# A change to a kernel

A Trainium2 kernel in Tile. Each change is traced through the code before it is run; then its result is given, and at the end why.

## The inputs

From the reference program:

~~~python
D_MODEL = 1024
BATCH = 1
SEQ = 512
DEPTH = 2
N_MIXERS = 2
N_HEADS = 4
QK_DIM = D_MODEL // (2 * N_HEADS)
V_DIM = D_MODEL // N_HEADS
CHUNK = 128
GATE_CAP = 15.0
CONV_WIDTH = 3
D_FF = 4 * D_MODEL
EPS = 1e-6
N_MLSTM_LAYERS = (DEPTH + 1) // 2
N_CONV_LAYERS = DEPTH // 2
QK_COLS = N_HEADS * QK_DIM
MLSTM_IN = 2 * QK_COLS + 2 * D_MODEL + 2 * N_HEADS
CONV_IN = 3 * D_MODEL
kernel_name = "hybrid_mlstm_shortconv_sqrelu"
_drawn_inputs = setup_inputs
def setup_inputs(seed: int = 0) -> dict:
    key = jax.random.key(seed)
    ks = jax.random.split(key, 12)
    f32 = jnp.float32
    x = jax.random.normal(ks[0], (BATCH, SEQ, D_MODEL), f32)
    norm_g = 1.0 + 0.05 * jax.random.normal(ks[1], (DEPTH, 4, D_MODEL), f32)
    w_in_mlstm = jax.random.normal(ks[2], (N_MLSTM_LAYERS, D_MODEL, MLSTM_IN), f32) * D_MODEL ** -0.5
    i_bias = -3.0 + 0.1 * jax.random.normal(ks[3], (N_MLSTM_LAYERS, N_HEADS), f32)
    f_bias = (jnp.linspace(3.0, 6.0, N_HEADS, dtype=f32)[None, :]
              + 0.1 * jax.random.normal(ks[4], (N_MLSTM_LAYERS, N_HEADS), f32))
    b_gates_mlstm = jnp.concatenate([i_bias, f_bias], axis=-1)
    g_hnorm = 1.0 + 0.05 * jax.random.normal(ks[5], (N_MLSTM_LAYERS, D_MODEL), f32)
    w_out_mlstm = jax.random.normal(ks[6], (N_MLSTM_LAYERS, D_MODEL, D_MODEL), f32) * D_MODEL ** -0.5
    w_in_conv = jax.random.normal(ks[7], (N_CONV_LAYERS, D_MODEL, CONV_IN), f32) * D_MODEL ** -0.5
    w_conv = jax.random.normal(ks[8], (N_CONV_LAYERS, CONV_WIDTH, D_MODEL), f32) * CONV_WIDTH ** -0.5
    w_out_conv = jax.random.normal(ks[9], (N_CONV_LAYERS, D_MODEL, D_MODEL), f32) * D_MODEL ** -0.5
    w_mlp_up = jax.random.normal(ks[10], (DEPTH, D_MODEL, D_FF), f32) * D_MODEL ** -0.5
    w_mlp_down = jax.random.normal(ks[11], (DEPTH, D_FF, D_MODEL), f32) * D_FF ** -0.5
    return {"x": x, "norm_g": norm_g, "w_in_mlstm": w_in_mlstm, "b_gates_mlstm": b_gates_mlstm,
            "g_hnorm": g_hnorm, "w_out_mlstm": w_out_mlstm, "w_in_conv": w_in_conv,
            "w_conv": w_conv, "w_out_conv": w_out_conv, "w_mlp_up": w_mlp_up,
            "w_mlp_down": w_mlp_down}
def setup_inputs(seed=0):
    import zlib
    import numpy as np
    out = dict(_drawn_inputs(seed))
    spreads = {}
    factors = {}
    for name, (base, spread) in spreads.items():
        noise = np.random.default_rng([zlib.crc32(name.encode()), seed]).standard_normal(out[name].shape)
        drawn = base * np.exp(spread * noise) if base else spread * noise
        out[name] = __import__('jax').numpy.asarray(drawn.astype(out[name].dtype))
    for name, factor in factors.items():
        out[name] = (out[name] * factor).astype(out[name].dtype)
    return out
~~~

## The kernel

This version passes the check below. Lines that stand in the diff are not repeated here, as marked.

~~~python
from contextlib import ExitStack
import concourse.bass as bass
import concourse.tile as tile
from concourse import mybir
from concourse.masks import make_identity
from concourse._compat import with_exitstack
F32 = mybir.dt.float32
F32R = mybir.dt.float32r
BF16 = mybir.dt.bfloat16
AF = mybir.ActivationFunctionType
ALU = mybir.AluOpType
P = 128
D = 1024
S = 512
NT = S // P
KO = D // P
H = 4
DK = 128
DV = 256
VA = DV + 1
QK = H * DK
FF = 4 * D
G = 4
# ... lines 24 to 35 stand in the diff
    tc: tile.TileContext,
    x: bass.AP,
    norm_g: bass.AP,
    w_in_mlstm: bass.AP,
    b_gates: bass.AP,
    g_hnorm: bass.AP,
    w_out_mlstm: bass.AP,
    w_in_conv: bass.AP,
    w_conv: bass.AP,
    w_out_conv: bass.AP,
    w_up: bass.AP,
    w_dn: bass.AP,
    out: bass.AP,
):
    nc = tc.nc
    x2, out2 = x[0], out[0]
# ... lines 52 to 57 stand in the diff
        return psum("pu", 4)
    def pd():
        return psum("pd", 2)
    def pt():
        return psum("pt", 2)
    def half_kb(dtype=F32, n=512):
        return big.tile([P, n], dtype, tag="t2", name="t2", bufs=NT2)
    def split(dst_hi, dst_lo, src):
        hi = nc.scalar.copy(dst_hi, src)
        lo = nc.vector.tensor_tensor(
# ... lines 68 to 92 stand in the diff
                step(BLOCK * (t1 - t0) / NT / 4)
# ... lines 94 to 100 stand in the diff
    queue = []
    def put_off(us, fn):
        queue.append([us, fn])
    def step(us):
        for item in queue:
            item[0] -= us
        while queue and queue[0][0] <= 0:
            queue.pop(0)[1]()
    def flush(n=0):
        while len(queue) > n:
            queue.pop(0)[1]()
    def proj_T_many(sources, xT, then, pb):
        n = min(pb, len(sources))
        ws = [cols_piece(*src) for src in sources[:n]]
        os = [pu() if i < 4 else pd() for i in range(n)]
        for t0, t1 in STEPS:
            flush(NT - t1)
            for i in range(n):
                proj_T(os[i], ws[i], xT, t0, t1)
                if t1 == NT:
                    then(i, os[i])
        for i in range(n, len(sources)):
            w = cols_piece(*sources[i])
            o = pu()
            proj_T(o, w, xT, 0, NT)
            then(i, o)
    ident = const.tile([P, P], F32, name="ident")
    make_identity(nc, ident)
    mhalf = const.tile([P, 2], F32, name="mhalf")
    nc.vector.memset(mhalf, -0.5)
    def gain(i, k):
        g = const.tile([P, D], F32, tag="gain", name="gain", bufs=2)
        nc.sync.dma_start(g, norm_g[i, k].partition_broadcast(P))
        return g
    def small(n=1):
        return const.tile([P, n], F32, tag="small", name="small", bufs=16)
    def rstd_of(ms, n=2):
        r = small()
        nc.vector.scalar_tensor_tensor(
            out=r, in0=ms[:, 0:1], scalar=EPS, in1=ms[:, 1:2], op0=ALU.add, op1=ALU.add
        )
        for i in range(2, n):
            nc.vector.tensor_tensor(out=r, in0=r, in1=ms[:, i : i + 1], op=ALU.add)
# ... lines 144 to 163 stand in the diff
        ms = small(2)
        for hf, hs in enumerate(halves()):
            part_ms(xt[:, hs], ms, hf)
        r = rstd_of(ms)
        xns = []
        for hs, gh in zip(halves(), g if isinstance(g, list) else [g[:, hs] for hs in halves()]):
            xn = half_kb()
            ins = nc.vector.scalar_tensor_tensor(
                out=xn, in0=xt[:, hs], scalar=r, in1=gh, op0=ALU.mult, op1=ALU.mult
            )
            xns.append(xn)
        def turn():
            for q, xn in enumerate(xns):
                tp = pt()
                for k in range(4):
# ... lines 179 to 187 stand in the diff
        put_off(late, turn)
    def add_normed(yg, ms, xt, store):
        r = rstd_of(ms, len(yg))
        for hs, y in yg:
            nc.vector.scalar_tensor_tensor(
                out=xt[:, hs], in0=y, scalar=r, in1=xt[:, hs], op0=ALU.mult, op1=ALU.add
# ... lines 194 to 203 stand in the diff
        parts = [halves() for _ in range(NT)]
        if ends:
            parts[NT - 1] = halves()[:1] + halves(4)[2:]
        ygs = [[] for _ in range(NT)]
        mss = [None] * NT
        def ks(o, t, cs, k0, k1):
            hf, c0 = divmod(cs.start, 512)
            n = cs.stop - cs.start
            for k in range(k0, k1):
# ... lines 213 to 219 stand in the diff
                )
        def done(o, t, cs):
            n = cs.stop - cs.start
            step(BLOCK * n / 512)
            i = len(ygs[t])
            if i == 0:
                mss[t] = small(len(parts[t]))
            yg = half_kb(n=n)
            ygs[t].append((cs, yg))
            last = i == len(parts[t]) - 1
            o = o[:, 0:n]
            if accs is None:
                part_ms(o, mss[t], i)
                nc.vector.tensor_tensor(out=yg, in0=o, in1=g[:, cs], op=ALU.mult)
            else:
                y = accs[t][:, cs]
                nc.vector.tensor_tensor(out=y, in0=y, in1=o, op=ALU.add)
                part_ms(y, mss[t], i)
                eng = nc.vector if ends and t == NT - 1 else nc.gpsimd
                eng.tensor_tensor(out=yg, in0=y, in1=g[:, cs], op=ALU.mult)
            if last:
                tail(t, ygs[t], mss[t])
        for hf in range(2):
            ws[hf] = [
                piece(
                    wm[r0 + 2 * i * P : r0 + 2 * (i + 1) * P, halves()[hf]].rearrange(
                        "(k p) m -> p k m", p=P
                    ),
                    2,
                )
                for i in range(4)
            ]
            os = [pd() for _ in range(2)]
            first = KO - 2 if hf == 0 else 0
            for t in range(2):
                ks(os[t], t, parts[t][hf], 0, first)
            for t in range(2):
                ks(os[t], t, parts[t][hf], first, KO)
                done(os[t], t, parts[t][hf])
        for t in range(2, NT):
            for cs in parts[t]:
                o = pd()
# ... lines 262 to 271 stand in the diff
        return wi[2 * i * P : 2 * (i + 1) * P, c0 : c0 + 512].rearrange("(k p) m -> p k m", p=P)
    def v_half(hf, ws, before, after):
        for t in range(NT):
            before(t)
            o = pu()
            for ko in range(KO):
                if ko % 2 == 0:
# ... lines 279 to 291 stand in the diff
            )
            after(t)
    grow = const.tile([1, D], F32, tag="gain", name="grow", bufs=2)
# ... lines 295 to 303 stand in the diff
    gps = [pu() for _ in range(2)]
    for hs, o in zip(halves(), gps):
        nc.tensor.matmul(o, ones, grow[:, hs], start=True, stop=True)
    normed, turn = pre_norm(0, xs[0], gps, xT, None)
    with tc.issue_after(normed):
        ws = [halved(raws[0], 2)]
    hi, lo = turn()
    def next_x(t):
        if t + 1 < NT:
            if t > 0:
                load_x(t + 1)
            pre_norm(t + 1, xs[t + 1], g0, xT, 2.6)
    with tc.issue_after(hi), tc.issue_after(lo):
        ws.append(halved(raws[1], 2))
        for hs, o in zip(halves(), gps):
            nc.scalar.copy(g0[:, hs], o)
# ... lines 320 to 326 stand in the diff
            graw,
# ... lines 328 to 334 stand in the diff
            gw[:, :, 32 * e : 32 * e + H],
            gw[:, :, 64 + 32 * e : 64 + 32 * e + H],
            graw[:, :, e * H : (e + 1) * H],
        )
    bg = const.tile([P, 1], F32, name="bg")
    nc.gpsimd.memset(bg, 0.0)
    bcol = b_gates[0].rearrange("(n one) -> n one", one=1)
    later(nc.sync.dma_start(bg[0:H, :], bcol[0:H]))
    later(nc.sync.dma_start(bg[32 : 32 + H, :], bcol[H : 2 * H]))
    bgc = const.tile([P, 1], F32, name="bgc")
    later(
        nc.vector.tensor_scalar(out=bgc, in0=bg, scalar1=1.0 / CAP, scalar2=None, op0=ALU.mult)
    )
    qT = [None] * H
    kT = [None] * H
    qk = [None] * H
    gp = pd()
    for ko in range(KO):
        for part in range(2):
# ... lines 354 to 367 stand in the diff
            nc.vector.tensor_copy(qk[h][:, 0, :], o)
            qT[h] = qk[h][:, 0, :]
    qkw = []
    def qk_blocks(i0, i1):
        for i in range(i0, i1):
            while len(qkw) < min(2 * H, i + 3):
                h, q = len(qkw) // 2, len(qkw) % 2
                qkw.append(cols_piece(wi, (0 if q else QK) + h * DK))
            o = pu()
# ... lines 377 to 388 stand in the diff
    nc.vector.tensor_tensor(out=glow, in0=gp[0:GR, :], in1=glow, op=ALU.add)
    nc.scalar.activation(th, glow, AF.Tanh, bias=bgc[0:GR], scale=1.0 / CAP)
    thi, thf = th[0:H, :], th[32:GR, :]
    e, u, lnu, nb = rows(), rows(), rows(), rows()
    nc.scalar.activation(e, thf, AF.Exp, scale=-CAP)
    nc.vector.tensor_scalar(out=u, in0=e, scalar1=1.0, scalar2=None, op0=ALU.add)
    nc.scalar.activation(lnu, u, AF.Ln)
    nc.vector.tensor_scalar(out=u, in0=u, scalar1=1.0, scalar2=None, op0=ALU.subtract)
    nc.vector.reciprocal(u, u)
    nc.vector.tensor_tensor(out=e, in0=e, in1=u, op=ALU.mult)
    nc.vector.tensor_tensor(out=lnu, in0=lnu, in1=e, op=ALU.mult)
    reset = rows()
    nc.gpsimd.memset(reset, 1.0)
    nc.gpsimd.memset(reset.rearrange("h (c l) -> h c l", l=P)[:, :, 0:1], 0.0)
    nc.vector.tensor_tensor_scan(nb, reset, lnu, 0.0, op0=ALU.mult, op1=ALU.add)
    T1 = half_kb()
    nc.gpsimd.memset(T1, 0.0)
    a = T1[0:H, :]
    nc.vector.scalar_tensor_tensor(
        out=a, in0=thi, scalar=CAP, in1=nb, op0=ALU.mult, op1=ALU.add
    )
    M = rows()
    mprev = const.tile([H, NT + 1], F32, name="mprev")
    nc.gpsimd.memset(mprev, 0.0)
    for c in range(NT):
        cs = slice(c * P, (c + 1) * P)
        nc.vector.tensor_tensor_scan(
            M[:, cs], a[:, cs], a[:, cs], mprev[:, c : c + 1], op0=ALU.max, op1=ALU.max
        )
        last = slice((c + 1) * P - 1, (c + 1) * P)
        nc.vector.tensor_tensor(
            out=mprev[:, c + 1 : c + 2], in0=M[:, last], in1=nb[:, last], op=ALU.subtract
        )
    def by_chunk(r):
        return r.rearrange("h (c l) -> h c l", l=P)
    M3 = by_chunk(M)
    nc.vector.tensor_tensor(
        out=by_chunk(T1[32 : 32 + H, :]),
        in0=mprev[:, 0:NT].unsqueeze(2).broadcast_to([H, NT, P]),
        in1=M3,
        op=ALU.subtract,
    )
    nc.vector.tensor_tensor(out=T1[64 : 64 + H, :], in0=nb, in1=M, op=ALU.subtract)
    nc.vector.tensor_tensor(
        out=by_chunk(T1[96 : 96 + H, :]),
        in0=by_chunk(a),
        in1=M3[:, :, P - 1 : P].broadcast_to([H, NT, P]),
        op=ALU.subtract,
    )
    qk_blocks(1, 4)
    cps = pt()
    for c in range(NT):
        nc.tensor.transpose(cps[:, c * P : (c + 1) * P], T1[:, c * P : (c + 1) * P], ident)
    cp4 = cps.rearrange("p (c q m) -> p c q m", c=NT, q=4)
    acol = const.tile([P, NT, H], F32, name="acol")
    nc.scalar.copy(acol, cp4[:, :, 0, 0:H])
    ecol = const.tile([P, NT, 3, H], F32, name="ecol")
    nc.scalar.activation(ecol, cp4[:, :, 1:4, 0:H], AF.Exp)
    qk_blocks(4, 5)
    lastp = half_kb(n=P)
    nc.gpsimd.tensor_copy(lastp, ident[:, P - 1 : P].to_broadcast([P, P]))
    dps = pt()
    nc.tensor.matmul(dps[:, 0 : NT * H], lastp, ecol[:, :, 0, :], start=True, stop=True)
    dec = const.tile([P, NT, H], F32, name="dec")
    nc.vector.tensor_copy(dec.rearrange("p c h -> p (c h)"), dps[:, 0 : NT * H])
    M2 = big.tile([P, S], F32R, tag="t2", name="M2", bufs=NT2)[0:GR, :]
    nc.gpsimd.memset(M2.bitcast(F32), 0.0)
    split(M2[0:H, :], M2[32:GR, :], M)
    sel = big.tile([P, H, P], F32R, tag="t2", name="sel", bufs=NT2)[0:GR, :, :]
    nc.gpsimd.memset(sel.bitcast(F32), 0.0)
    for h in range(H):
        for p0 in (0, 32):
            nc.vector.tensor_copy(
# ... lines 462 to 468 stand in the diff
        mb = pt()
        nc.tensor.matmul(mb, sel[:, h, :], M2, start=True, stop=True)
        for c in range(NT):
            nc.scalar.activation(
                DT[:, h, c, :],
                mb[:, c * P : (c + 1) * P],
                AF.Exp,
                bias=acol[:, c, h : h + 1],
                scale=-1.0,
            )
        nc.gpsimd.affine_select(
            out=DT[:, h, :, :],
            in_=DT[:, h, :, :],
            compare_op=ALU.is_ge,
            fill=0.0,
            base=0,
            pattern=[[0, NT], [1, P]],
            channel_multiplier=-1,
# ... lines 487 to 496 stand in the diff
        for h in range(H):
            nc.tensor.matmul(
# ... lines 499 to 505 stand in the diff
        )
        if c < NT - 1:
            kp = pd()
# ... lines 509 to 515 stand in the diff
            )
# ... lines 517 to 527 stand in the diff
            else:
                ep = pd()
                nc.tensor.matmul(ep[:, 0:VA], qT[h][:, cs], C[h], start=True, stop=True)
                nc.scalar.mul(comb[c][:, h, :], ep[:, 0:VA], ecol[:, c, 0, h : h + 1])
                nc.vector.tensor_tensor(
                    out=comb[c][:, h, :], in0=comb[c][:, h, :], in1=ip[:, 0:VA], op=ALU.add
                )
# ... lines 535 to 543 stand in the diff
                    nc.vector.scalar_tensor_tensor(
                        out=Cn,
                        in0=C[h],
                        scalar=dec[:, c, h : h + 1],
                        in1=vp[:, 0:VA],
                        op0=ALU.mult,
                        op1=ALU.add,
                    )
                C[h] = Cn
        hs = slice(2 * hf, 2 * hf + 2)
        r = small(2)
        den = comb[c][:, hs, DV:VA].rearrange("p h one -> p (h one)")
        nc.vector.scalar_tensor_tensor(
            out=r, in0=den, scalar=-1.0, in1=ecol[:, c, 1, hs], op0=ALU.mult, op1=ALU.max
        )
        nc.vector.tensor_tensor(out=r, in0=r, in1=den, op=ALU.max)
        nc.vector.reciprocal(r, r)
        ms = small(2)
        for i in range(2):
            nc.scalar.activation(
                junk(DV), comb[c][:, 2 * hf + i, 0:DV], AF.Square, scale=float(DV) ** -0.5,
                accum_out=ms[:, i : i + 1],
            )
        f = small(2)
        nc.vector.tensor_tensor(out=f, in0=r, in1=r, op=ALU.mult)
        nc.vector.tensor_tensor(out=f, in0=f, in1=ms, op=ALU.mult)
        nc.vector.tensor_scalar(out=f, in0=f, scalar1=EPS, scalar2=None, op0=ALU.add)
        nc.gpsimd.tensor_tensor(out=f, in0=f, in1=mhalf, op=ALU.pow)
        nc.vector.tensor_tensor(out=f, in0=f, in1=r, op=ALU.mult)
        for i in range(2):
            hh = comb[c][:, 2 * hf + i, 0:DV]
            nc.vector.tensor_scalar(
                out=hh, in0=hh, scalar1=f[:, i : i + 1], scalar2=None, op0=ALU.mult
            )
    vrow = half_kb(n=P)[0:32, :]
    nc.sync.dma_start(vrow[0:24, :], w_conv[0].rearrange("k (j p) -> (k j) p", p=P))
    nc.sync.dma_start(vrow[24:32, :], g_hnorm[0].rearrange("(j p) -> j p", p=P))
    vps = pt()
# ... lines 582 to 588 stand in the diff
        put_off(late, lambda: gated(j, sg))
    def gated(j, sg):
        h, e0 = j // 2, (j % 2) * P
        tp = pt()
        for c in range(NT):
            nc.tensor.transpose(tp[:, c * P : (c + 1) * P], comb[c][:, h, e0 : e0 + P], ident)
        pr = half_kb()
# ... lines 596 to 603 stand in the diff
            core(t - 1, 0)
    v_half(1, [piece(v_src(1, i), 2) for i in range(4)], lambda t: None, scores_and_core)
    for j in range(KO):
        w = cols_piece(wi, 2 * QK + D + j * P)
        o = pu()
        proj_T(o, w, xT, 0, NT)
# ... lines 610 to 687 stand in the diff
            us["c"] = half_kb()
            nc.scalar.copy(us["c"], o)
        elif what == 1:
            u = half_kb(n=S + 2)
            nc.gpsimd.memset(u[:, 0:2], 0.0)
            nc.vector.tensor_tensor(out=u[:, 2:], in0=o, in1=us["c"], op=ALU.mult)
            y = half_kb()
            nc.vector.tensor_scalar(
                out=y, in0=u[:, 0:S], scalar1=vcol[:, j : j + 1], scalar2=None, op0=ALU.mult
            )
            for k in range(1, 3):
                nc.vector.scalar_tensor_tensor(
                    out=y,
                    in0=u[:, k : k + S],
                    scalar=vcol[:, 8 * k + j : 8 * k + j + 1],
                    in1=y,
                    op0=ALU.mult,
                    op1=ALU.add,
                )
            us["y"] = y
# ... lines 708 to 721 stand in the diff
    "w_conv", "w_out_conv", "w_mlp_up", "w_mlp_down",
]
_OUTS = [((1, 512, 1024), "float32")]
def kernel(**inputs):
    import numpy as _np
    import concourse.bacc as _bacc
    import concourse.tile as _tile
    from concourse import mybir as _mybir
    from concourse.bass_utils import run_bass_kernel_spmd as _run
    nc = _bacc.Bacc("TRN2", target_bir_lowering=False, num_devices=1)
    arrays, args = {}, []
    for name in _INS:
        a = _np.ascontiguousarray(inputs[name])
        arrays[f"in_{name}_dram"] = a
        args.append(nc.dram_tensor(f"in_{name}_dram", a.shape, _mybir.dt.from_np(a.dtype), kind="ExternalInput").ap())
    for i, (shape, dtype) in enumerate(_OUTS):
        dt = _mybir.dt.from_np(_np.dtype(dtype))
        args.append(nc.dram_tensor(f"out_{i}_dram", shape, dt, kind="ExternalOutput").ap())
    with _tile.TileContext(nc) as tc:
        tile_hybrid_trunk(tc, *args)
    r = _run(nc, [arrays], core_ids=[0])
    got = tuple(r.results[0][f"out_{i}_dram"] for i in range(len(_OUTS)))
    return got[0]
~~~

## The check

Each version is built for the chip and then run in the instruction-level simulator with its race detector on. The run must end, and the outputs must be finite and agree with the reference within bounds. A version can fail by a data race, a semaphore race, a deadlock, NaN or inf, wrong values, a read of memory that it has not written, or a refusal by the build. The simulator fills memory that was never written with NaN and refuses most reads of bytes that still belong to an earlier tile. Tile gives a tile its slot at its first write; tiles of one tag take their slots in the order in which the code first writes them, while other ready work may be reordered; a deadlock over slots is found when the kernel is built. The race detector takes semaphore waits and drains, with what follows from them, as order. Queue order serves between TensorE's matmuls and transposes, except in the row-tile case below; on another engine it does not order a compute instruction's write after an earlier compute instruction's read, whatever the distance. It also counts as data races, when nothing orders them, two engines on one PSUM bank and 32-partition quadrant, reads included; two matmuls from different row tiles of one tiling mode into one bank and quadrant; and two Pool instructions in which different Q7 cores both read or both write the same 16 partitions, the cores being counted from each operand's start partition. A wait on an engine's compute instruction covers its earlier compute instructions. Most reads of SBUF or PSUM bytes last written under another tensor's name are refused, padding included.

## Change 1, to the kernel above

~~~diff
--- before.py
+++ after.py
@@ -24,12 +24,14 @@
 CAP = 15.0
 EPS = 1e-6
 STEPS = ((0, 2), (2, 4))
-NRAW = 2
-WSPLIT = 1
-NW = 9
+NU = 15
+NHB = 4
+NRAW = 7
 NT2 = 8
 LATE = 10.4
 BLOCK = 5.2
+PROD = 2.86
+AHEAD = 3
 @with_exitstack
 def tile_hybrid_trunk(
     ctx: ExitStack,
@@ -52,6 +54,7 @@
     const = ctx.enter_context(tc.tile_pool(name="const", bufs=1))
     big = ctx.enter_context(tc.tile_pool(name="big", bufs=1))
     ps = ctx.enter_context(tc.tile_pool(name="ps", bufs=1, space=bass.MemoryType.PSUM))
+    dram = ctx.enter_context(tc.tile_pool(name="dram", bufs=1, space=bass.MemoryType.DRAM))
     def psum(tag, bufs):
         return ps.tile([P, 512], F32, tag=tag, name=tag, bufs=bufs)
     def pu():
@@ -68,25 +71,33 @@
             out=dst_lo, in0=src, in1=dst_hi.bitcast(F32), op=ALU.subtract
         )
         return hi.ins, lo.ins
-    def load(src, a, tag="raw", bufs=NRAW):
-        raw = big.tile([P, 1024], F32, tag=tag, name="raw", bufs=bufs)
+    def unit(shape, dtype=F32):
+        return big.tile([P] + shape, dtype, tag="u", name="u", bufs=NU)
+    def pair(dtype=F32R):
+        return big.tile([P, 2, 2, 2, 256], dtype, tag="hb", name="hb", bufs=NHB)
+    def raw_tile(shape, dtype=F32):
+        return big.tile([P] + shape, dtype, tag="raw", name="raw", bufs=NRAW)
+    def load(src, a):
+        raw = raw_tile([1024])
         nc.sync.dma_start(raw.rearrange("p (a b) -> p a b", a=a), src)
         return raw
     def piece(src, a):
         return halved(load(src, a), a)
     def halved(raw, a):
-        w = big.tile([P, 2, 1024], F32R, tag="w", name="w", bufs=NW)
-        for hs in halves(WSPLIT):
-            split(w[:, 0, hs], w[:, 1, hs], raw[:, hs])
+        w = unit([2, 1024], F32R)
+        split(w[:, 0, :], w[:, 1, :], raw)
         return w.rearrange("p s (a b) -> p s a b", a=a)
     def cols_piece(wm, c0):
         return piece(wm[:, c0 : c0 + P].rearrange("(ko p) m -> p ko m", p=P), KO)
     def mm3(o, lhs, rhs, first, last):
         lh, ll = lhs
         rh, rl = rhs
-        nc.tensor.matmul(o, lh, rh, start=first, stop=False)
-        nc.tensor.matmul(o, lh, rl, start=False, stop=False)
-        nc.tensor.matmul(o, ll, rh, start=False, stop=last)
+        nc.tensor.matmul(o, lh, rh, start=first, stop=False, skip_group_check=True)
+        nc.tensor.matmul(o, lh, rl, start=False, stop=False, skip_group_check=True)
+        nc.tensor.matmul(o, ll, rh, start=False, stop=last, skip_group_check=True)
+    def rows_of(hT, k, t):
+        c = (t % 2) * P
+        return [hT[k // 2][:, i, t // 2, k % 2, c : c + P] for i in range(2)]
     def proj_T(o, w, xT, t0, t1):
         for ko in range(KO):
             if ko % 2 == 0:
@@ -94,7 +105,7 @@
             mm3(
                 o[:, t0 * P : t1 * P],
                 (w[:, 0, ko, :], w[:, 1, ko, :]),
-                (xT[0][:, t0:t1, ko, :], xT[1][:, t0:t1, ko, :]),
+                [xT.f[i][ko // 4][:, ko % 4, t0 * P : t1 * P] for i in range(2)],
                 ko == 0,
                 ko == KO - 1,
             )
@@ -144,20 +155,57 @@
         nc.gpsimd.tensor_tensor(out=r, in0=r, in1=mhalf[:, 0:1], op=ALU.pow)
         return r
     def junk(n):
-        return big.tile([P, n], BF16, tag="junk", name="junk", bufs=2)
+        return big.tile([P, n], BF16, tag="junk", name="junk", bufs=1)
     def part_ms(src, ms, i):
         n = src.shape[-1]
         nc.scalar.activation(
             junk(n), src, AF.Square, scale=float(D) ** -0.5, accum_out=ms[:, i : i + 1]
         )
-    def x_tile():
-        return big.tile([P, H * VA], F32, tag="xr", name="xr", bufs=4)
-    def acc_tile():
-        return big.tile([P, H * VA], F32, tag="acc", name="acc", bufs=4)
-    def new_xT():
-        return [
-            big.tile([P, NT, KO, P], F32R, tag=f"xT{s}", name=f"xT{s}", bufs=1) for s in range(2)
-        ]
+    class Plain:
+        def __init__(self):
+            self.f = [[unit([4, S], F32R) for _ in range(2)] for _ in range(2)]
+        def take(self, t, q, tp):
+            c = slice(t * P, (t + 1) * P)
+            return split(
+                self.f[0][q][:, :, c], self.f[1][q][:, :, c], tp.rearrange("p (k n) -> p k n", k=4)
+            )
+    class Seven:
+        def __init__(self):
+            self.f = {}
+            self.keep = [None, None]
+            self.first = None
+        def part(self, name, c, src):
+            if name not in self.f:
+                self.f[name] = unit([2, 4, 256], F32R)
+            f = self.f[name]
+            split(f[:, 0, :, c], f[:, 1, :, c], src)
+        def take(self, t, q, tp):
+            c = slice((t % 2) * P, (t % 2 + 1) * P)
+            a = tp.rearrange("p (k n) -> p k n", k=4)
+            if t < 2:
+                if t == 0:
+                    self.keep[q] = raw_tile([4, 256])
+                self.part(("a11", "a12")[q], c, a)
+                nc.scalar.copy(self.keep[q][:, :, c], a)
+                return
+            if q == 0:
+                self.first = a
+                return
+            tt = nc.vector.tensor_tensor
+            k0, k1 = (k[:, :, c] for k in self.keep)
+            def temp():
+                return half_kb().rearrange("p (k n) -> p k n", k=4)
+            s22, r3, p1 = temp(), temp(), temp()
+            nc.scalar.copy(s22, a)
+            tt(out=p1, in0=self.first, in1=s22, op=ALU.subtract)
+            tt(out=r3, in0=k0, in1=self.first, op=ALU.subtract)
+            self.part("p1", c, p1)
+            self.part("r3", c, r3)
+            tt(out=k0, in0=p1, in1=k0, op=ALU.subtract)
+            tt(out=k1, in0=k0, in1=k1, op=ALU.add)
+            self.part("p4", c, k1)
+            self.part("n2", c, k0)
+            self.part("a22", c, s22)
     def halves(n=2):
         return [slice(i * D // n, (i + 1) * D // n) for i in range(n)]
     def pre_norm(t, xt, g, xT, late):
@@ -179,9 +227,7 @@
                     nc.tensor.transpose(
                         tp[:, k * P : (k + 1) * P], xn[:, k * P : (k + 1) * P], ident
                     )
-                hi = xT[0][:, t, 4 * q : 4 * q + 4, :].rearrange("p k n -> p (k n)")
-                lo = xT[1][:, t, 4 * q : 4 * q + 4, :].rearrange("p k n -> p (k n)")
-                last = split(hi, lo, tp)
+                last = xT.take(t, q, tp)
             return last
         if late is None:
             return ins.ins, turn
@@ -194,10 +240,6 @@
             )
             if store is not None:
                 nc.sync.dma_start(store[:, hs], xt[:, hs])
-    def hb():
-        return big.tile([P, 2, S], F32R, tag="hb", name="hb", bufs=8)
-    def scratch(a, b):
-        return big.tile([P, a, b], F32, tag="w", name="scratch", bufs=NW)
     def last_product(wm, r0, hT, g, tail, accs=None, ends=False):
         flush()
         ws = {}
@@ -213,7 +255,7 @@
                 w = ws[hf][k // 2]
                 mm3(
                     o[:, 0:n],
-                    (hT[k][:, 0, t * P : (t + 1) * P], hT[k][:, 1, t * P : (t + 1) * P]),
+                    rows_of(hT, k, t),
                     (w[:, 0, k % 2, c0 : c0 + n], w[:, 1, k % 2, c0 : c0 + n]),
                     k == 0,
                     k == KO - 1,
@@ -262,10 +304,13 @@
                 ks(o, t, cs, 0, KO)
                 done(o, t, cs)
     wi = w_in_mlstm[0]
-    xT = new_xT()
-    xs = [x_tile() for _ in range(NT)]
+    xT = Plain()
+    def token_tiles():
+        ts = [unit([2, D]) for _ in range(NT // 2)]
+        return [ts[t // 2][:, t % 2, :] for t in range(NT)]
+    xs = token_tiles()
     def load_x(t):
-        nc.sync.dma_start(xs[t][:, :D], x2[t * P : (t + 1) * P, :])
+        nc.sync.dma_start(xs[t], x2[t * P : (t + 1) * P, :])
     v = [None] * NT
     def v_src(hf, i):
         c0 = 2 * QK + hf * 512
@@ -279,13 +324,15 @@
                     step(BLOCK / 4)
                 mm3(
                     o,
-                    (xT[0][:, t, ko, :], xT[1][:, t, ko, :]),
+                    [xT.f[i][ko // 4][:, ko % 4, t * P : (t + 1) * P] for i in range(2)],
                     (ws[ko // 2][:, 0, ko % 2, :], ws[ko // 2][:, 1, ko % 2, :]),
                     ko == 0,
                     ko == KO - 1,
                 )
             if hf == 0:
-                v[t] = x_tile().rearrange("p (h e) -> p h e", h=H)
+                if t % 2 == 0:
+                    v[t : t + 2] = [unit([2, H, VA])] * 2
+                v[t] = v[t][:, t % 2]
                 nc.gpsimd.memset(v[t][:, :, DV : DV + 1], 1.0)
             nc.scalar.copy(
                 v[t][:, 2 * hf : 2 * hf + 2, 0:DV], o.rearrange("p (h e) -> p h e", h=2)
@@ -295,9 +342,9 @@
     nc.sync.dma_start(grow, norm_g[0, 0].rearrange("(one n) -> one n", one=1))
     for hs in halves():
         nc.sync.dma_start(xs[0][:, hs], x2[0:P, hs])
-    raws = [load(v_src(0, i), 2, "hb", 8) for i in range(2)]
+    raws = [load(v_src(0, i), 2) for i in range(2)]
     load_x(1)
-    raws += [load(v_src(0, i), 2, "hb", 8) for i in range(2, 4)]
+    raws += [load(v_src(0, i), 2) for i in range(2, 4)]
     ones = const.tile([1, P], F32, name="ones")
     nc.vector.memset(ones, 1.0)
     g0 = const.tile([P, D], F32, tag="gain", name="gain", bufs=2)
@@ -320,7 +367,7 @@
         next_x(0)
         ws += [halved(raw, 2) for raw in raws[2:]]
     v_half(0, ws, lambda t: next_x(t) if t > 0 else None, lambda t: None)
-    graw = big.tile([P, KO, 2 * H], F32, tag="raw", name="graw", bufs=NRAW)
+    graw = raw_tile([KO, 2 * H])
     later = tc.keep_in_program_order
     later(
         nc.sync.dma_start(
@@ -328,7 +375,7 @@
             wi[:, 2 * QK + 2 * D : 2 * QK + 2 * D + 2 * H].rearrange("(ko p) m -> p ko m", p=P),
         )
     )
-    gw = big.tile([P, KO, P], F32R, tag="hb", name="gw", bufs=8)
+    gw = raw_tile([KO, P], F32R)
     nc.gpsimd.memset(gw.bitcast(F32), 0.0)
     for e in range(2):
         split(
@@ -354,14 +401,16 @@
             nc.tensor.matmul(
                 gp,
                 gw[:, ko, :],
-                xT[part][:, :, ko, :],
+                xT.f[part][ko // 4][:, ko % 4, :],
                 start=ko == 0 and part == 0,
                 stop=ko == KO - 1 and part == 1,
             )
     def take_qk(i, o):
         h = i // 2
         if i % 2 == 0:
-            qk[h] = big.tile([P, 2, S], F32, tag="hb", name="qk", bufs=8)
+            if h % 2 == 0:
+                qk[h : h + 2] = [pair(F32).rearrange("p a b c n -> p a (b c n)")] * 2
+            qk[h] = qk[h][:, h % 2, :].rearrange("p (a n) -> p a n", a=2)
             nc.scalar.mul(qk[h][:, 1, :], o, float(DK) ** -0.5)
             kT[h] = qk[h][:, 1, :]
         else:
@@ -377,12 +426,12 @@
             proj_T(o, qkw[i], xT, 0, NT)
             take_qk(i, o)
     qk_blocks(0, 1)
-    row_tiles = [acc_tile() for _ in range(4)]
+    row_tiles = [unit([4, S]) for _ in range(2)]
     row_i = [0]
     def rows():
         i = row_i[0]
         row_i[0] += 1
-        return row_tiles[i // 2][0:H, (i % 2) * S : (i % 2 + 1) * S]
+        return row_tiles[i // 4][0:H, i % 4, :]
     GR = 32 + H
     glow, th = half_kb()[0:GR, :], half_kb()[0:GR, :]
     nc.vector.tensor_copy(glow, gp[64 : 64 + GR, :])
@@ -462,7 +511,7 @@
                 sel[p0 : p0 + H, h, :],
                 ident[p0 : p0 + H, p0 + h : p0 + h + 1].to_broadcast([H, P]),
             )
-    DT = scratch(4, S).rearrange("p h (c l) -> p h c l", c=NT)
+    DT = pair(F32).rearrange("p a b c (d l) -> p (a b) (c d) l", l=P)
     for h in range(H):
         if h == 2:
             qk_blocks(5, 6)
@@ -487,10 +536,15 @@
         )
     qk_blocks(6, 8)
     comb = [None] * NT
-    Pm = scratch(NT, S)
-    kw = scratch(NT, S)
+    Pm = [None] * NT
+    kw = [None] * NT
     C = [None] * H
-    Cs = [big.tile([P, H, VA], F32, tag="hb", name="C", bufs=8) for _ in range(2)]
+    Cs = unit([2, H, VA])
+    def chunk_of(ts, c):
+        if c % 2 == 0:
+            ts[c : c + 2] = [raw_tile([2, S])] * 2
+        ts[c] = ts[c][:, c % 2, :]
+        return ts[c].rearrange("p (h l) -> p h l", h=H)
     def scores(c):
         cs = slice(c * P, (c + 1) * P)
         sp = pd()
@@ -499,7 +553,7 @@
                 sp[:, h * P : (h + 1) * P], kT[h][:, cs], qT[h][:, cs], start=True, stop=True
             )
         nc.vector.tensor_tensor(
-            out=Pm[:, c, :].rearrange("p (h l) -> p h l", h=H),
+            out=chunk_of(Pm, c),
             in0=sp.rearrange("p (h l) -> p h l", h=H),
             in1=DT[:, :, c, :],
             op=ALU.mult,
@@ -509,7 +563,7 @@
             for h in range(H):
                 nc.tensor.transpose(kp[:, h * P : (h + 1) * P], kT[h][:, cs], ident)
             nc.vector.tensor_tensor(
-                out=kw[:, c, :].rearrange("p (h l) -> p h l", h=H),
+                out=chunk_of(kw, c),
                 in0=kp.rearrange("p (h l) -> p h l", h=H),
                 in1=ecol[:, c, 2, :].unsqueeze(2).broadcast_to([P, H, P]),
                 op=ALU.mult,
@@ -517,11 +571,13 @@
     def core(c, hf):
         cs = slice(c * P, (c + 1) * P)
         if hf == 0:
-            comb[c] = acc_tile().rearrange("p (h e) -> p h e", h=H)
+            if c % 2 == 0:
+                comb[c : c + 2] = [unit([2, H, VA])] * 2
+            comb[c] = comb[c][:, c % 2]
         for h in range(2 * hf, 2 * hf + 2):
             ip = pt()
             nc.tensor.matmul(
-                ip[:, 0:VA], Pm[:, c, h * P : (h + 1) * P], v[c][:, h, :], start=True, stop=True
+                ip[:, 0:VA], Pm[c][:, h * P : (h + 1) * P], v[c][:, h, :], start=True, stop=True
             )
             if c == 0:
                 nc.scalar.copy(comb[c][:, h, :], ip[:, 0:VA])
@@ -535,9 +591,9 @@
             if c < NT - 1:
                 vp = pd()
                 nc.tensor.matmul(
-                    vp[:, 0:VA], kw[:, c, h * P : (h + 1) * P], v[c][:, h, :], start=True, stop=True
+                    vp[:, 0:VA], kw[c][:, h * P : (h + 1) * P], v[c][:, h, :], start=True, stop=True
                 )
-                Cn = Cs[c % 2][:, h, :]
+                Cn = Cs[:, c % 2, h, :]
                 if c == 0:
                     nc.vector.tensor_copy(Cn, vp[:, 0:VA])
                 else:
@@ -582,7 +638,12 @@
     nc.tensor.transpose(vps[:, 0:32], vrow, ident[0:32, 0:32])
     vcol = const.tile([P, 32], F32, name="vcol")
     nc.vector.tensor_copy(vcol, vps[:, 0:32])
-    hT = [None] * KO
+    hT = [None] * (KO // 2)
+    def put_pair(ts, j, src):
+        if j % 2 == 0:
+            ts[j // 2] = pair()
+        f = ts[j // 2]
+        split(f[:, 0, :, j % 2, :], f[:, 1, :, j % 2, :], src.rearrange("p (a n) -> p a n", a=2))
     def take_o(j, o, late):
         sg = half_kb()
         nc.scalar.activation(sg, o, AF.Sigmoid)
@@ -596,8 +657,7 @@
         nc.vector.scalar_tensor_tensor(
             out=pr, in0=tp, scalar=vcol[:, 24 + j : 25 + j], in1=sg, op0=ALU.mult, op1=ALU.mult
         )
-        hT[j] = hb()
-        split(hT[j][:, 0, :], hT[j][:, 1, :], pr)
+        put_pair(hT, j, pr)
     def scores_and_core(t):
         scores(t)
         if t > 0:
@@ -610,78 +670,165 @@
         take_o(j, o, BLOCK if j < KO - 1 else 0)
         if j <= NT:
             core((j - 1) % NT, 0 if j == 0 else 1)
-    xs = [None] * NT
-    def tail_to(gn, nxt):
+    xs = token_tiles()
+    xd = [dram.tile([P, D], F32, name=f"xd{t}") for t in range(NT)]
+    def tail_to(gn, nxt, aside=False):
         def tail(t, yg, ms2):
             if nxt is None:
                 add_normed(yg, ms2, xs[t], out2[t * P : (t + 1) * P, :])
             else:
                 add_normed(yg, ms2, xs[t], None)
                 pre_norm(t, xs[t], gn, nxt, LATE)
+                if aside:
+                    nc.sync.dma_start(xd[t], xs[t])
         return tail
     for t in range(NT):
-        xs[t] = x_tile()
-        nc.sync.dma_start(xs[t][:, :D], x2[t * P : (t + 1) * P, :])
-    xT2 = new_xT()
-    last_product(w_out_mlstm[0], 0, hT, gain(0, 1), tail_to(gain(0, 2), xT2))
+        load_x(t)
+    xT2 = Seven()
+    last_product(w_out_mlstm[0], 0, hT, gain(0, 1), tail_to(gain(0, 2), xT2, True))
+    def prod(o, fw, fx, first):
+        for p in range(4):
+            step(PROD / 4)
+            for u in range(2):
+                mm3(
+                    o[:, u * 256 : (u + 1) * 256],
+                    [fw[:, i, p, u * P : (u + 1) * P] for i in range(2)],
+                    [fx[:, i, p, :] for i in range(2)],
+                    first and p == 0 and u == 0,
+                    p == 3,
+                )
+    class Quad:
+        def __init__(self, wm, c0, c1, xT, take):
+            self.wm, self.cols, self.xT, self.take = wm, (c0, c1), xT, take
+        def block(self, kh, nh):
+            c = self.cols[nh]
+            raw = raw_tile([4, 256])
+            nc.sync.dma_start(
+                raw,
+                self.wm[kh * 512 : (kh + 1) * 512, c : c + 256].rearrange("(p q) m -> q p m", q=P),
+            )
+            return raw
+        def factor(self, src):
+            w = unit([2, 4, 256], F32R)
+            split(w[:, 0], w[:, 1], src)
+            return w
+        def values(self):
+            return raw_tile([2, 2, 256])
+        def begin(self, a=None):
+            f = self.factor(a if a is not None else self.block(0, 0))
+            self.x = pu()
+            prod(self.x, f, self.xT.f["a11"], True)
+            self.ca = self.values()
+            nc.scalar.copy(self.ca[:, 1], by_tile(self.x))
+        def first_done(self, c=None):
+            f = self.factor(c if c is not None else self.block(1, 0))
+            prod(self.x, f, self.xT.f["a12"], False)
+            self.take(0, 0, self.ca[:, 0], by_tile(self.x))
+        def run(self, begun):
+            tt = nc.vector.tensor_tensor
+            f = self.xT.f
+            a, b = self.block(0, 0), self.block(0, 1)
+            if not begun:
+                self.begin(a)
+            ca = self.ca
+            tt(out=a, in0=a, in1=b, op=ALU.add)
+            w = self.factor(a)
+            z = pu()
+            prod(z, w, f["p1"], True)
+            cb = self.values()
+            nc.scalar.copy(cb[:, 1], by_tile(z))
+            c, d = self.block(1, 0), self.block(1, 1)
+            if not begun:
+                self.first_done(c)
+            tt(out=b, in0=b, in1=d, op=ALU.add)
+            w = self.factor(b)
+            y = pu()
+            prod(y, w, f["r3"], True)
+            nc.scalar.copy(cb[:, 0], by_tile(y))
+            w = self.factor(d)
+            tt(out=a, in0=a, in1=d, op=ALU.add)
+            w6 = self.factor(a)
+            prod(z, w, f["p4"], False)
+            tt(out=a, in0=a, in1=c, op=ALU.add)
+            w4 = self.factor(a)
+            prod(y, w6, f["n2"], False)
+            tt(out=ca[:, 1], in0=by_tile(y), in1=ca[:, 1], op=ALU.add)
+            tt(out=cb[:, 0], in0=ca[:, 1], in1=cb[:, 0], op=ALU.subtract)
+            tt(out=cb[:, 0], in0=by_tile(z), in1=cb[:, 0], op=ALU.subtract)
+            tt(out=cb[:, 1], in0=cb[:, 1], in1=ca[:, 1], op=ALU.subtract)
+            o = pu()
+            prod(o, w4, f["a22"], True)
+            self.take(1, 0, cb[:, 0], None)
+            self.take(1, 1, cb[:, 1], None)
+            tt(out=ca[:, 1], in0=by_tile(o), in1=ca[:, 1], op=ALU.add)
+            self.take(0, 1, ca[:, 1], None)
+    def by_tile(o):
+        return o.rearrange("p (u n) -> p u n", u=2)
     def mlp(i, xT, gy, tail, ends=False):
-        hs = {}
-        def take(j, o):
-            r = half_kb()
-            nc.scalar.activation(r, o, AF.Relu)
-            q = half_kb()
-            nc.vector.scalar_tensor_tensor(
-                out=q, in0=o, scalar=0.0, in1=r, op0=ALU.max, op1=ALU.mult
-            )
-            hs[j] = hb()
-            split(hs[j][:, 0, :], hs[j][:, 1, :], q)
-        def up(g):
-            for j in range(g * G, (g + 1) * G):
-                w = cols_piece(w_up[i], j * P)
-                o = pu()
-                proj_T(o, w, xT, 0, NT)
-                take(j, o)
         NG = FF // P // G
-        ys = [None] * NT
+        hs = [None] * (FF // P // 2)
+        def quad(g):
+            def take(nh, half, c, o):
+                j = 2 * g + nh
+                if o is not None:
+                    nc.scalar.activation(c, o, AF.Relu)
+                else:
+                    o = c
+                nc.vector.scalar_tensor_tensor(
+                    out=c, in0=o, scalar=0.0, in1=c, op0=ALU.max, op1=ALU.mult
+                )
+                if hs[j] is None:
+                    hs[j] = pair()
+                split(hs[j][:, 0, half], hs[j][:, 1, half], c)
+            return Quad(w_up[i], g * 512, g * 512 + 256, xT, take)
+        ys = []
         def down(g):
-            ws = [
-                piece(w_dn[i][j * P : (j + 1) * P, :].rearrange("p (a m) -> p a m", a=1), 1)
-                for j in range(g * G, (g + 1) * G)
-            ]
-            for t in range(NT):
-                if g == 0:
-                    ys[t] = acc_tile()
-                for hf in range(2):
+            if g == 0:
+                ys.extend(token_tiles())
+            for hf, cs in enumerate(halves()):
+                ws = [
+                    piece(
+                        w_dn[i][r * P : (r + 2) * P, cs].rearrange("(k p) m -> p k m", p=P), 2
+                    )
+                    for r in (g * G, g * G + 2)
+                ]
+                for t in range(NT):
                     o = pd()
                     for k in range(G):
-                        hk = hs[g * G + k]
+                        w = ws[k // 2]
                         mm3(
                             o,
-                            (hk[:, 0, t * P : (t + 1) * P], hk[:, 1, t * P : (t + 1) * P]),
-                            (
-                                ws[k][:, 0, 0, hf * 512 : (hf + 1) * 512],
-                                ws[k][:, 1, 0, hf * 512 : (hf + 1) * 512],
-                            ),
+                            rows_of(hs, g * G + k, t),
+                            (w[:, 0, k % 2, :], w[:, 1, k % 2, :]),
                             k == 0,
                             k == G - 1,
                         )
-                    yh = ys[t][:, hf * 512 : (hf + 1) * 512]
+                    yh = ys[t][:, cs]
                     if g == 0:
                         nc.scalar.copy(yh, o)
                     else:
                         nc.vector.tensor_tensor(out=yh, in0=yh, in1=o, op=ALU.add)
-        proj_T_many([(w_up[i], j * P) for j in range(2 * G)], xT, take, 6)
-        down(0)
-        for g in range(1, NG - 2):
-            up(g + 1)
+        flush(2)
+        quads = [quad(g) for g in range(NG)]
+        for qd in quads[:AHEAD]:
+            qd.begin()
+        for qd in quads[:AHEAD]:
+            qd.first_done()
+        flush()
+        for g in range(2):
+            quads[g].run(True)
+        for g in range(NG - 2):
             down(g)
-        up(NG - 1)
-        last = FF // P - KO
-        last_product(w_dn[i], last * P, [hs[last + k] for k in range(KO)], gy, tail, ys, ends)
-    xT3 = new_xT()
+            quads[g + 2].run(g + 2 < AHEAD)
+            if g == NG - 4:
+                xs[:] = token_tiles()
+                for t in range(NT):
+                    nc.sync.dma_start(xs[t], xd[t])
+        last_product(w_dn[i], FF - D, hs[-(KO // 2) :], gy, tail, ys, ends)
+    xT3 = Plain()
     mlp(0, xT2, gain(0, 3), tail_to(gain(1, 0), xT3))
     us = {}
-    yT = [None] * KO
+    yT = [None] * (KO // 2)
     def take_c(i, o):
         j, what = i // 3, i % 3
         if what == 0:
@@ -708,14 +855,13 @@
         else:
             q = half_kb()
             nc.vector.tensor_tensor(out=q, in0=o, in1=us["y"], op=ALU.mult)
-            yT[j] = hb()
-            split(yT[j][:, 0, :], yT[j][:, 1, :], q)
+            put_pair(yT, j, q)
     seg = (D, 2 * D, 0)
     proj_T_many(
         [(w_in_conv[0], seg[i % 3] + (i // 3) * P) for i in range(3 * KO)], xT3, take_c, 6
     )
-    xT4 = new_xT()
-    last_product(w_out_conv[0], 0, yT, gain(1, 1), tail_to(gain(1, 2), xT4))
+    xT4 = Seven()
+    last_product(w_out_conv[0], 0, yT, gain(1, 1), tail_to(gain(1, 2), xT4, True))
     mlp(1, xT4, gain(1, 3), tail_to(None, None), ends=True)
 _INS = [
     "x", "norm_g", "w_in_mlstm", "b_gates_mlstm", "g_hnorm", "w_out_mlstm", "w_in_conv",
~~~

### Trace

1. Hunks in order.
 - Constants: NU=15, NHB=4, NRAW=7 (was 2), PROD and AHEAD=3 new, NW and WSPLIT gone.
 - A DRAM pool is added.
 - `unit` (tag "u"), `pair` ("hb") and `raw_tile` ("raw") are added, `halved` now takes a unit, and `mm3` gets `skip_group_check`.
 - `rows_of` and `proj_T` index new layouts.
 - `Plain` and `Seven` hold the transposed activations. `junk` has 1 buffer.
 - xs, v, rows, Cs and comb are paired into units. Pm, kw, graw, gw and the first v raws move to "raw". qk, DT and hT move to "hb".
 - `xd` DRAM tiles hold the residual aside.
 - `prod` and `Quad` form the up product by seven block products, and `mlp` is rewritten around begin, first_done, run and down.
 - The conv yT uses pairs, and xT4 is a `Seven`.

2. Space in bytes per partition.
 - "u": the largest tile is [2,4,257] F32 = 8224, a multiple of 32; 15 give 123360.
 - "hb": 4 × 8192 = 32768. "raw": 7 × 4096 = 28672.
 - "t2": 514 × 4 = 2056, padded to 2080; 8 give 16640. junk: 1024.
 - The big pool is 202464.
 - const: ident 512, mhalf 32, gain 8192, small 512, ones 512, bg, bgc and mprev 96, acol 64, ecol 192, dec 64, vcol 128, so 10304.
 - The total is 212768. The SBUF page of the Trainium skill leaves about 208 KiB usable, so very little remains. It fits by this sum, narrowly.

3. Do the two column halves in `prod` clear each other? Only `first and p == 0 and u == 0` starts. That start clears the bank's bits. The u=1 columns find clear bits and overwrite, and later p adds. The second `prod(..., False)` into x, z or y adds to set bits, after the ScalarE copy of the partial sum. This is the PSUM page's first idiom for groups sharing a bank, so it closes.

4. Is the algebra right? Let the activations be A11, A12, A21, A22.
 - `p1` = A21−A22, `r3` = A11−A21, k0 = p1−A11 = `n2`, and `p4` = k0+A12.
 - Weights are a = B11, b = B12, c = B21, d = B22. Then z1 = (a+b)p1, y1 = (b+d)r3, y = y1+(a+b+d)n2, z = z1+d·p4, and o = (a+b+d+c)A22.
 - U = y + aA11 is stored in ca[:,1].
 - cb[:,0] = z−(U−y1). The A11, A12, A21 and A22 terms leave bA11+dA12, the wanted value.
 - cb[:,1] = z1−U gives, per term, A21: a+b−(−(b+d)+(a+b+d)) = b; A22: −(a+b)+(a+b+d) = d; A11: −((b+d)−(a+b+d)+a) = 0. The result is bA21+dA22.
 - ca[:,1] = o+U: A21 has coefficient a, and A22 has (a+b+c+d)−(a+b+d) = c. Every block agrees.

5. Attention storage. `chunk_of` makes a tile at even c and slices it at odd c. Pm uses two raws, kw uses two, and kw[3] is never read. `comb[2:4]` is made at core(2,0) before core(3,0). DT's view merges to [128,4,4,128] with uniform steps. In "hb", qk takes 2 and DT 1, then hT0 enters at gated(0). DT and the first qk pair have no readers left by gated(2), so four slots serve.

6. Units, at the tightest place: the last product of mlp(0). Eight weights and two xs are live. `turn(0)` is emitted in done(2, first half), since 10.4 − 5.2 − 5.2 = 0, and it writes four `Plain` units. The ys unit of tokens 0 and 1 has had its last access in done(1). 8 + 2 + 1 + 4 = 15, which is exactly NU, so it closes.

7. Pairs at the start of mlp. `first_done` for three quads writes hs[0], hs[2] and hs[4], then run(0) writes hs[1], and run(1) asks for hs[3] as a fifth pair. Does down(0) need hs[3]? It reads hs[0] and hs[1] only, and its weights wait on nothing of hs[3], so ready work could pass the blocked split. No cycle is proved in this tag.

8. The raw tag at the start of mlp(0), slots counted in order of first write.
 - Each `begin()` loads a block, splits it and drops it. Then `self.ca = self.values()` takes a raw tile, written by `nc.scalar.copy(self.ca[:, 1], by_tile(self.x))`. After `quads[:AHEAD]`, ca0, ca1 and ca2 are held: 3.
 - The two keep tiles drop after the flushed turn(3).
 - The `first_done()` blocks are dropped after their factors.
 - run(0) has begun=True: `a, b = self.block(0, 0), self.block(0, 1)` brings 5. `cb = self.values()`, written by the copy of z, brings 6. `c, d = self.block(1, 0), self.block(1, 1)`: c brings 7, and d is the eighth against NRAW=7.

9. Can any of the seven leave before d is loaded?
 - a is next touched for good by `tt(out=a, in0=a, in1=d...)`, which reads d.
 - b has `tt(out=b, in0=b, in1=d...)`.
 - c is last read by `tt(out=a, in0=a, in1=c...)`, after a has taken d.
 - cb[:,0] is filled from y, whose weights are b+d.
 - ca0 is read after y has its n2 part, from the factor of a with d.
 - ca1 and ca2 are last used in run(1) and run(2), whose own a and b are raw tiles first written after d.

 Every holder waits on d, directly or through tag order, and d waits for a holder to leave. Reordering other ready work cannot open this.

10. Is the count peculiar to run(0)? In run(1), ca1, ca2, a, b, cb, c, d make 7, which fits. In run(3), ca, a, b, cb, c, d make 6, which fits. Only the first run, with three ca held, goes over by one.

11. Residual aside. xd is stored after `add_normed` and read at g == NG − 4 = 4, through named DRAM tiles, so the bytes have a writer. The reload needs two units: 7 + 2 + 2 live, plus at most two or three factors, within 15.

12. Weighing. Space fits narrowly, and algebra, PSUM bits and units hold. The raw tag needs eight tiles at once where seven exist, in a closed wait around d of the first quad. It does not depend on schedule and is met when slots are given during the build. The forecast is a deadlock over slots.

Verdict before the run: it deadlocks (chance of passing: 4 in 100).

### Result

The version deadlocked.

~~~text
DeadlockException: Deadlock detected!
Tile gain_5968 (needed by I-5969, InstDMACopy from kernel.py::144) is waiting for a slot of tag 'gain' (without tag= or offset=, a tile's tag is its name) of pool 'const' (bufs=2); all of that tag's slots are held by gain_1904, gain_1906.
Tile raw_2171 (needed by I-2172, InstDMACopy from kernel.py::706) is waiting for a slot of tag 'raw' (without tag= or offset=, a tile's tag is its name) of pool 'big' (bufs=7); all of that tag's slots are held by raw_1938, raw_1970, raw_2002, raw_2134, raw_2136, raw_2167, raw_2169.
If the tiles on a line above must be live at the same time, raise bufs= for their tag or give some of them another tag.
  line 886, in kernel: with _tile.TileContext(nc) as tc:
~~~

## Trying a fix

Steps 8 to 10 found this fault: `raw_2171` is d of the first `run`, and the seven listed holders, raw_1938 to raw_2169, are three ca, a, b, cb and c against bufs=7. The `gain_5968` line is likely a consequence. A begun quad needs c only in its last sum, so c can be loaded after b is spent, keeping AHEAD=3.

~~~diff
--- before.py
+++ after.py
@@ -738,5 +738,6 @@
             cb = self.values()
             nc.scalar.copy(cb[:, 1], by_tile(z))
-            c, d = self.block(1, 0), self.block(1, 1)
+            c = None if begun else self.block(1, 0)
+            d = self.block(1, 1)
             if not begun:
                 self.first_done(c)
@@ -750,4 +751,6 @@
             w6 = self.factor(a)
             prod(z, w, f["p4"], False)
+            if begun:
+                c = self.block(1, 0)
             tt(out=a, in0=a, in1=c, op=ALU.add)
             w4 = self.factor(a)
~~~

In the first run, three ca, a, b, cb and d make exactly seven. The factor of b+d then releases b without needing c, so c gets its slot. Unbegun quads keep their old order and need six. Space and algebra are unchanged. Remaining risks are the fifth pair hs[3] in "hb", which must wait for down(0), the narrow spare space, and any later fault that the deadlock hid. Chance of passing: 77 in 100.

The patched version passed the check.

The pass confirms that a build with seven `raw` slots no longer deadlocks, and that the five-pair order in "hb" and the space hold; the patched version was not run on a chip. The patch cures the fault. A begun quad gives up the early load of c. Setting `AHEAD` to 2 would by the same count also need seven, but begins one quad fewer ahead.

## Why change 1 failed

By the stated rule for Tile, tiles of one tag are first written in the order in which the code writes them, and reordering other ready work cannot lift a wait that every holder of the tag shares. Before the change, the two `raw` slots held only a loaded block until it was split, so no `raw` tile was kept across a later load. The change put results and operands that live long into the same tag.

On a chip. The build stops while the instructions are being ordered, so no program exists and nothing reaches a chip.

The trace in hindsight. The forecast was right. Steps 8 and 9 decided it: the count of holders with d as the eighth tile agrees with the message, and each holder's release does depend on d. Step 1 is wrong in a detail that bears on nothing: `graw` already had tag `raw`, and `qk` and `hT` already had tag `hb`, so none of them moved; `qk` and `hT` only changed their pairing. Step 8 calls turn(3) flushed, but by the printed delays the `step` calls in `prod` use up its 10.4 within the first `first_done()`, before `flush()`; either way it comes before the first `run`, so the count of holders stands. Step 7 left the fifth pair open, and step 6 filled 15 of 15 units; both stand in the patched version, as does the narrow margin of step 2, and its pass shows that they do not fail the check. Step 11's count was partly an estimate; the pass shows only that the version builds and runs with it.

To carry over. When several results are begun ahead and held in the same tag as the operands loaded later, count the live tiles at each load, above all at the first full run, where all held results coincide. Where they already fill the tag, check whether any holder can leave without that load and without a later tile of the tag.
